# Rescheduling of the attention query tiles, the RG-LRU convolution and GELU pipeline, and the latent-query rounding across PE, ACT and DVE

A Trainium2 kernel in raw Bass, reviewed for correctness before it was run.

## The reference

~~~python
import math
import jax, jax.numpy as jnp
from jax import lax
import numpy as np
D_MODEL = 1024
BATCH = 1
SEQ = 256
DEPTH = 2
N_A_LAYERS = DEPTH // 2
N_B_LAYERS = DEPTH - N_A_LAYERS
N_DENSE_LAYERS = (DEPTH + 1) // 2
N_MOE_LAYERS = DEPTH // 2
N_META = 16
RG_BLOCK_WIDTH = 128
D_RNN = (4 * D_MODEL // 3) // RG_BLOCK_WIDTH * RG_BLOCK_WIDTH
N_RG_BLOCKS = D_RNN // RG_BLOCK_WIDTH
CONV_WIDTH = 4
RG_C = 8.0
N_HEADS = D_MODEL // 64
QK_NOPE = 64
QK_ROPE = 32
V_HEAD = 64
KV_LORA = D_MODEL // 4
Q_LORA = 3 * D_MODEL // 8
ROPE_THETA = 10000.0
Q_BLOCK = 128
D_FF = 3 * D_MODEL
N_EXPERTS = 8
TOP_K = 2
E_FF = 7 * D_MODEL // 2
RMS_EPS = 1e-6
kernel_name = "yoco_rglru_mla_moe_hybrid"
def rms_norm(x, gain):
    xf = x.astype(jnp.float32)
    y = xf * lax.rsqrt(jnp.mean(xf * xf, axis=-1, keepdims=True) + RMS_EPS) * gain.astype(jnp.float32)
    return y.astype(x.dtype)
def rope_tables(t_len):
    pos = jnp.arange(t_len, dtype=jnp.float32)
    inv = ROPE_THETA ** (-jnp.arange(0, QK_ROPE, 2, dtype=jnp.float32) / QK_ROPE)
    ang = pos[:, None] * inv[None, :]
    return jnp.cos(ang), jnp.sin(ang)
def apply_rope(x, cos, sin):
    xf = x.astype(jnp.float32)
    x1, x2 = jnp.split(xf, 2, axis=-1)
    out = jnp.concatenate([x1 * cos - x2 * sin, x2 * cos + x1 * sin], axis=-1)
    return out.astype(x.dtype)
def _lru_combine(e1, e2):
    a1, b1 = e1
    a2, b2 = e2
    return a1 * a2, a2 * b1 + b2
def rglru_block(u, w_in, conv_w, conv_b, ga_w, ga_b, gx_w, gx_b, lam, w_out):
    b, t, _ = u.shape
    y, xr = jnp.split(u @ w_in, 2, axis=-1)
    xp = jnp.pad(xr, ((0, 0), (CONV_WIDTH - 1, 0), (0, 0)))
    xc = conv_b + sum(xp[:, k:k + t] * conv_w[k] for k in range(CONV_WIDTH))
    xb = xc.reshape(b, t, N_RG_BLOCKS, RG_BLOCK_WIDTH)
    r = jax.nn.sigmoid(jnp.einsum('btnc,ncd->btnd', xb, ga_w).reshape(b, t, D_RNN) + ga_b)
    ig = jax.nn.sigmoid(jnp.einsum('btnc,ncd->btnd', xb, gx_w).reshape(b, t, D_RNN) + gx_b)
    log_a = -RG_C * r.astype(jnp.float32) * jax.nn.softplus(-lam.astype(jnp.float32))
    a = jnp.exp(log_a)
    bx = jnp.sqrt(-jnp.expm1(2.0 * log_a)) * (ig * xc).astype(jnp.float32)
    _, hs = lax.associative_scan(_lru_combine, (a, bx), axis=1)
    return (jax.nn.gelu(y) * hs.astype(u.dtype)) @ w_out
def shared_latent_kv(h, kv_norm, w_dkv, latent_norm, w_ukv, cos, sin):
    b, t, _ = h.shape
    u = rms_norm(h, kv_norm)
    ckv, k_rope = jnp.split(u @ w_dkv, [KV_LORA], axis=-1)
    ckv = rms_norm(ckv, latent_norm)
    kv = (ckv @ w_ukv).reshape(b, t, N_HEADS, QK_NOPE + V_HEAD)
    k_nope, v = jnp.split(kv, [QK_NOPE], axis=-1)
    k_rope = apply_rope(k_rope, cos, sin)
    return k_nope, k_rope, v
def mla_block(u, k_nope, k_rope, v, w_dq, q_norm, w_uq, w_o, cos, sin):
    b, t, _ = u.shape
    cq = rms_norm(u @ w_dq, q_norm)
    q = (cq @ w_uq).reshape(b, t, N_HEADS, QK_NOPE + QK_ROPE)
    q_nope, q_rope = jnp.split(q, [QK_NOPE], axis=-1)
    q_rope = apply_rope(q_rope, cos[:, None, :], sin[:, None, :])
    n_blk = -(-t // Q_BLOCK)
    pad = n_blk * Q_BLOCK - t
    padt = lambda z: jnp.pad(z, [(0, 0), (0, pad)] + [(0, 0)] * (z.ndim - 2))
    q_nope, q_rope, kn, kr, vv = padt(q_nope), padt(q_rope), padt(k_nope), padt(k_rope), padt(v)
    scale = (QK_NOPE + QK_ROPE) ** -0.5
    neg = jnp.finfo(jnp.float32).min
    outs = []
    for blk in range(n_blk):
        s0, e = blk * Q_BLOCK, (blk + 1) * Q_BLOCK
        s = (jnp.einsum('bqhd,bkhd->bhqk', q_nope[:, s0:e], kn[:, :e])
             + jnp.einsum('bqhr,bkr->bhqk', q_rope[:, s0:e], kr[:, :e])).astype(jnp.float32) * scale
        mask = jnp.arange(s0, e)[:, None] >= jnp.arange(e)[None, :]
        p = jax.nn.softmax(jnp.where(mask, s, neg), axis=-1).astype(vv.dtype)
        outs.append(jnp.einsum('bhqk,bkhd->bqhd', p, vv[:, :e]))
    o = jnp.concatenate(outs, axis=1)[:, :t].reshape(b, t, N_HEADS * V_HEAD)
    return o @ w_o
def swiglu(u, w_gate_up, w_down):
    g, up = jnp.split(u @ w_gate_up, 2, axis=-1)
    return (jax.nn.silu(g) * up) @ w_down
def moe_swiglu(u, router_w, router_b, w_gate_up, w_down):
    b, t, d = u.shape
    tok = u.reshape(b * t, d)
    logits = (tok @ router_w).astype(jnp.float32) + router_b.astype(jnp.float32)
    probs = jax.nn.softmax(logits, axis=-1)
    top_p, top_i = lax.top_k(probs, TOP_K)
    top_p = top_p / jnp.sum(top_p, axis=-1, keepdims=True)
    gate = jnp.sum(jax.nn.one_hot(top_i, N_EXPERTS, dtype=jnp.float32) * top_p[..., None], axis=1)
    y = jnp.zeros_like(tok)
    for ex in range(N_EXPERTS):
        y = y + gate[:, ex:ex + 1].astype(tok.dtype) * swiglu(tok, w_gate_up[ex], w_down[ex])
    return y.reshape(b, t, d)
def setup_inputs(seed: int = 0) -> dict:
    key = jax.random.key(seed)
    ks = iter(jax.random.split(key, 48))
    nrm = lambda shape, fan_in: jax.random.normal(next(ks), shape, jnp.float32) * (fan_in ** -0.5)
    gain = lambda shape: 1.0 + 0.02 * jax.random.normal(next(ks), shape, jnp.float32)
    small = lambda shape, s=0.02: s * jax.random.normal(next(ks), shape, jnp.float32)
    na, nb, nd, nm = N_A_LAYERS, N_B_LAYERS, N_DENSE_LAYERS, N_MOE_LAYERS
    a_c = jax.random.uniform(next(ks), (na, D_RNN), jnp.float32, 0.9, 0.999)
    a_base = a_c ** (1.0 / RG_C)
    lam = jnp.log(a_base) - jnp.log1p(-a_base)
    return {
        "x": jax.random.normal(next(ks), (BATCH, SEQ, D_MODEL), jnp.float32),
        "meta_tokens": jax.random.normal(next(ks), (N_META, D_MODEL), jnp.float32),
        "a_pre_norm": gain((na, D_MODEL)),
        "a_w_in": nrm((na, D_MODEL, 2 * D_RNN), D_MODEL),
        "a_conv_w": nrm((na, CONV_WIDTH, D_RNN), CONV_WIDTH),
        "a_conv_b": small((na, D_RNN)),
        "a_gate_a_w": nrm((na, N_RG_BLOCKS, RG_BLOCK_WIDTH, RG_BLOCK_WIDTH), RG_BLOCK_WIDTH),
        "a_gate_a_b": small((na, D_RNN)),
        "a_gate_x_w": nrm((na, N_RG_BLOCKS, RG_BLOCK_WIDTH, RG_BLOCK_WIDTH), RG_BLOCK_WIDTH),
        "a_gate_x_b": small((na, D_RNN)),
        "a_lambda": lam,
        "a_w_out": nrm((na, D_RNN, D_MODEL), D_RNN),
        "a_post_norm": gain((na, D_MODEL)),
        "kv_norm": gain((D_MODEL,)),
        "kv_w_dkv": nrm((D_MODEL, KV_LORA + QK_ROPE), D_MODEL),
        "kv_latent_norm": gain((KV_LORA,)),
        "kv_w_ukv": nrm((KV_LORA, N_HEADS * (QK_NOPE + V_HEAD)), KV_LORA),
        "b_pre_norm": gain((nb, D_MODEL)),
        "b_w_dq": nrm((nb, D_MODEL, Q_LORA), D_MODEL),
        "b_q_norm": gain((nb, Q_LORA)),
        "b_w_uq": nrm((nb, Q_LORA, N_HEADS * (QK_NOPE + QK_ROPE)), Q_LORA),
        "b_w_o": nrm((nb, N_HEADS * V_HEAD, D_MODEL), N_HEADS * V_HEAD),
        "b_post_norm": gain((nb, D_MODEL)),
        "f_pre_norm": gain((nd, D_MODEL)),
        "f_w_gate_up": nrm((nd, D_MODEL, 2 * D_FF), D_MODEL),
        "f_w_down": nrm((nd, D_FF, D_MODEL), D_FF),
        "f_post_norm": gain((nd, D_MODEL)),
        "m_pre_norm": gain((nm, D_MODEL)),
        "m_router_w": nrm((nm, D_MODEL, N_EXPERTS), D_MODEL),
        "m_router_b": small((nm, N_EXPERTS), 0.01),
        "m_w_gate_up": nrm((nm, N_EXPERTS, D_MODEL, 2 * E_FF), D_MODEL),
        "m_w_down": nrm((nm, N_EXPERTS, E_FF, D_MODEL), E_FF),
        "m_post_norm": gain((nm, D_MODEL)),
    }
def reference(x, meta_tokens,
              a_pre_norm, a_w_in, a_conv_w, a_conv_b, a_gate_a_w, a_gate_a_b, a_gate_x_w, a_gate_x_b,
              a_lambda, a_w_out, a_post_norm,
              kv_norm, kv_w_dkv, kv_latent_norm, kv_w_ukv,
              b_pre_norm, b_w_dq, b_q_norm, b_w_uq, b_w_o, b_post_norm,
              f_pre_norm, f_w_gate_up, f_w_down, f_post_norm,
              m_pre_norm, m_router_w, m_router_b, m_w_gate_up, m_w_down, m_post_norm):
    b = x.shape[0]
    h = jnp.concatenate([jnp.broadcast_to(meta_tokens.astype(x.dtype)[None], (b, N_META, x.shape[2])), x], axis=1)
    t = h.shape[1]
    cos, sin = rope_tables(t)
    k_nope = k_rope = v = None
    for layer in range(DEPTH):
        if layer < N_A_LAYERS:
            i = layer
            mix = rglru_block(rms_norm(h, a_pre_norm[i]), a_w_in[i], a_conv_w[i], a_conv_b[i],
                              a_gate_a_w[i], a_gate_a_b[i], a_gate_x_w[i], a_gate_x_b[i],
                              a_lambda[i], a_w_out[i])
            h = h + rms_norm(mix, a_post_norm[i])
        else:
            if layer == N_A_LAYERS:
                k_nope, k_rope, v = shared_latent_kv(h, kv_norm, kv_w_dkv, kv_latent_norm, kv_w_ukv, cos, sin)
            i = layer - N_A_LAYERS
            mix = mla_block(rms_norm(h, b_pre_norm[i]), k_nope, k_rope, v,
                            b_w_dq[i], b_q_norm[i], b_w_uq[i], b_w_o[i], cos, sin)
            h = h + rms_norm(mix, b_post_norm[i])
        j = layer // 2
        if layer % 2 == 0:
            ff = swiglu(rms_norm(h, f_pre_norm[j]), f_w_gate_up[j], f_w_down[j])
            h = h + rms_norm(ff, f_post_norm[j])
        else:
            ff = moe_swiglu(rms_norm(h, m_pre_norm[j]), m_router_w[j], m_router_b[j], m_w_gate_up[j], m_w_down[j])
            h = h + rms_norm(ff, m_post_norm[j])
    return h[:, N_META:]
_drawn_inputs = setup_inputs
def setup_inputs(seed=0):
    import zlib
    import numpy as np
    out = dict(_drawn_inputs(seed))
    spreads = {}
    factors = {'a_gate_a_b': 4.531, 'b_q_norm': 8.0, 'm_post_norm': 6.145}
    for name, (base, spread) in spreads.items():
        noise = np.random.default_rng([zlib.crc32(name.encode()), seed]).standard_normal(out[name].shape)
        drawn = base * np.exp(spread * noise) if base else spread * noise
        out[name] = __import__('jax').numpy.asarray(drawn.astype(out[name].dtype))
    for name, factor in factors.items():
        out[name] = (out[name] * factor).astype(out[name].dtype)
    return out
~~~

## The kernel before

This version passed the check below.

Parts that the change does not touch are left out, as marked.

~~~python
from contextlib import ExitStack
import numpy as np
import concourse.bass as bass
from concourse import mybir
ALU = mybir.AluOpType
ACT = mybir.ActivationFunctionType
F32 = mybir.dt.float32
F32R = mybir.dt.float32r
I32 = mybir.dt.int32
AX_X = mybir.AxisListType.X
P = 128
D = 1024
KD = D // P
META, SEQ = 16, 256
T = META + SEQ
XB = [(0, 128), (128, 128), (256, 16)]
TB = [(META, 128), (META + 128, 128)]
NB = len(TB)
KB = [(0, META)] + TB
KX = META + P + META + P
SW = 448
ALL, REAL = slice(0, T), slice(META, T)
RNN = 1280
RB = RNN // P
HB = RB // 2
CONV = 4
HEADS, NOPE, ROPE, VD = 16, 64, 32, 64
QK = NOPE + ROPE
LORA, QLORA = 256, 384
KL, KQ = LORA // P, QLORA // P
FF = 3072
KF = FF // P
NE, TOPK = 8, 2
EF = 3584
NT = 512
UT = EF // NT
KE = EF // P
EPS = 1e-6
CHUNK = 2048
RAW, SPLIT = 6, 3
LAG = 3
BANKS = 6
PARAM = {}
# ... lines 44 to 49 left out
NPARAM = _n
CONST = {}
# ... lines 52 to 56 left out
NCONST = _n
def chunk_plan():
# ... lines 59 to 61 left out
    plan += [("y", j, KD * 256) for j in range(1, RB // 2)]
    plan += [("a_out", j, RB * P) for j in range(KD)]
    for j in range(KF // 2):
        plan += [("f_gate", j, KD * 256), ("f_up", j, KD * 256)]
    plan += [("f_down", j, KD * 256) for j in range(12)]
    plan += [("dkv", 0, KD * LORA), ("dq", 0, KD * 256), ("dqr", 0, KD * (P + ROPE))]
    plan += [("ukv", j, KL * D) for j in range(2)]
    plan += [("uq", j, KQ * 4 * QK) for j in range(4)]
    plan += [("b_out", j, KD * 256) for j in range(4)]
    return plan
PLAN = chunk_plan()
CH = {(name, j): n for n, (name, j, _) in enumerate(PLAN)}
NC0 = len(PLAN)
EC = 4 * UT + KE // 2
PAIRED = CH[("dqr", 0)]
def landings(n):
    return n // RAW + 1 + (n >= PAIRED and n % RAW == PAIRED % RAW)
assert EC % RAW == 0 and EC % SPLIT == 0
TURNED = ((), (0, 1, 2), (3, 4, 5), (6, 7))
def tile_plan():
    plan = [("uT", c, "L") for c in range(KD)]
    def gates(half):
        return [(g, m, "A") for m in range(half * HB, half * HB + HB) for g in ("r", "i")]
    for j in range(4):
        plan += [("xr", 2 * j, "A"), ("xr", 2 * j + 1, "A")] + [("hT", c, "A") for c in TURNED[j]]
    plan += gates(0) + [("xr", 8, "A"), ("xr", 9, "A"), ("y", 0, "A"), ("y", 1, "A")] + gates(1)
    plan += [("y", m, "A") for m in range(2, RB)] + [("a_out", m, "A") for m in range(KD)]
    for j in range(KF // 2):
        plan += [("f_g", 2 * j, "V"), ("f_g", 2 * j + 1, "V"), ("f_u", 2 * j, "V"), ("f_u", 2 * j + 1, "V")]
    plan += [("f_down", m, "A") for m in range(KD)] + [("ckv", m, "V") for m in range(KL)]
    plan += [("cq", m, "V") for m in range(KQ)] + [("krope", 0, "V")]
    for half in range(2):
        plan += [("kn", 4 * half + m, "A") for m in range(4)] + [("v", (b, half), "A") for b in range(3)]
    def queries(g):
        return [("qn", 2 * g, "A"), ("qn", 2 * g + 1, "A"), ("qro", g, "V"), ("qsw", g, "V")]
    plan += queries(0) + queries(1)[0:2]
    for h in range(HEADS):
        plan += [("s", h, "V")]
        if h == 0:
            plan += queries(1)[2:4]
        if h % 4 == 1 and 1 <= h // 4 < 3:
            plan += queries(h // 4 + 1)
        if h >= LAG:
            plan += [("pt", h - LAG, "A")]
    plan += [("pt", h, "A") for h in range(HEADS - LAG, HEADS)]
    plan += [("b_out", m, "A") for m in range(KD)]
    return plan
TILES = tile_plan()
TN = {(name, j): n for n, (name, j, _) in enumerate(TILES)}
EMPTIED = [sum(x[2] == TILES[n][2] for x in TILES[:n + 1]) for n in range(len(TILES))]
NORMS = [("a", KD), ("ao", KD), ("f", KD), ("fo", KD), ("b", KD), ("ckv", KL), ("cq", KQ), ("bo", KD)]
NORM = {name: i for i, (name, _) in enumerate(NORMS)}
PARTS = [("a", KD), ("f", KD), ("kv", KD), ("b", KD), ("ckv", KL), ("cq", KQ), ("o", KD)]
PART = {name: sum(k for _, k in PARTS[:i]) for i, (name, _) in enumerate(PARTS)}
NORMED = {name: n - PART["ckv"] for name, n in PART.items()}
WIDE = {"cq": REAL, "bo": REAL}
UPS = 4
UP_BANKS = (((0, 1), (2, 3)), ((4, 5), (0, 1)), ((2, 3), (4, 5)), ((0,), (1,)))
SLOTS = 2 * NE * P
ZEROED = 16 * 2 * (2 * NE + 1)
GELUS = [(0, 8), (8, RB)]
ADDED = {name: (i + 1) * (KD - 2) for i, name in enumerate(("ao", "f", "fo", "b", "bo"))}
RES = {"ao": 0, "fo": KD, "bo": 2 * KD}
SQ = {"f": 0, "b": KD, "m": 2 * KD}
def pieces(name, k, src, dst):
    if name == "dqr":
        q = k * P
        s = src[:, q:q + k * ROPE].rearrange("p (k n) -> p k n", k=k)
        d = dst[:, q:q + k * 3 * ROPE].rearrange("p (k n) -> p k n", k=k)
        h = ROPE // 2
        return [(dst[:, 0:q], src[:, 0:q]), (d[:, :, 0:h], s[:, :, h:ROPE]), (d[:, :, h:ROPE], s[:, :, 0:h]),
                (d[:, :, ROPE:2 * ROPE], s), (d[:, :, 2 * ROPE:3 * ROPE], s)]
    if name == "uq":
        s = src[:, 0:k * 4 * QK].rearrange("p (k h n) -> p k h n", k=k, h=4)
        d = dst[:, 0:k * 512].rearrange("p (k m) -> p k m", k=k)
# ... lines 137 to 150 left out
def yoco_kernel(nc, w, params, consts, gain_rows, x_tok, out):
    with ExitStack() as ctx:
        def sb(name, shape, dt=F32, stack=None):
            return (stack or ctx).enter_context(nc.sbuf_tensor(name, shape, dt))
        def sem(name):
            return ctx.enter_context(nc.semaphore(name))
# ... lines 157 to 165 left out
        banks = [ctx.enter_context(nc.psum_tensor(f"bank{i}", [P, 512], F32)) for i in range(8)]
# ... lines 167 to 222 left out
        SC = [(0, META, META + P), (META + P + 16, 0, KX)]
# ... lines 224 to 241 left out
        x_slots = nc.dram_tensor("x_slots", (SLOTS + P, D), F32, kind="Internal").ap()
        y_slots = nc.dram_tensor("y_slots", (SLOTS + P, D), F32, kind="Internal").ap()
# ... lines 244 to 332 left out
        TURNS, SILUS, MULTS = [8, 16, 24, 28], [4, 12, 20, 26], [8, 16, 24, 28]
# ... lines 334 to 336 left out
        def _(pe):
# ... lines 338 to 498 left out
            def turn_probs(h):
                pe.wait_ge(prob_done, h + 1)
                ps = bank_of("pt", h)
                p = s_sb[:, h % 4, :]
                for i, c in enumerate((0, SC[1][0] + META, SC[1][0] + META + P + META, P)):
                    last = nc.tensor.transpose(ps[:, P * i:P * i + P], p[:, c:c + P], ident)
                mark(last, ("tile", TN[("pt", h)]))
            def weigh(h):
                ps = banks[6 + h // 2 % 2]
                if h % 2 == 0 and h >= 4:
                    pe.wait_ge(act_lo, PART["o"] + h // 2 - 1)
                pe.wait_ge(emptied["A"], EMPTIED[TN[("pt", h)]])
# ... lines 511 to 516 left out
                mark(last, ("weighed", h))
            pe.wait_ge(act_lo, PART["cq"] + KQ)
            def queries(g, parts=(0, 1, 2, 3)):
                wc = chunk("uq", g)
                for i in parts:
                    name, m = (("qn", 2 * g), ("qn", 2 * g + 1), ("qro", g), ("qsw", g))[i]
                    columns_tile(name, m, wc, P * i, (cq_hi, cq_lo), KQ, P, *([("chunk", CH[("uq", g)])] if i == 3 else []),
                                 at=REAL)
            queries(0)
            queries(1, (0, 1))
            for h in range(HEADS):
                g = h // 4
                if h % 4 == 0:
                    pe.wait_ge(emptied["A"], EMPTIED[TN[("qn", 2 * g + 1)]])
                    pe.wait_ge(qrope_done, g + 1)
                    pe.wait_ge(krope_copied, 3)
                scores(h)
                if h == 0:
                    queries(1, (2, 3))
                if h % 4 == 1 and 1 <= g < 3:
                    queries(g + 1)
                if h >= LAG:
                    turn_probs(h - LAG)
                if h > LAG:
                    weigh(h - LAG - 1)
            for h in range(HEADS - LAG, HEADS):
                turn_probs(h)
                weigh(h - 1)
            weigh(HEADS - 1)
            for j in range(4):
                wc = chunk("b_out", j)
                for m in (2 * j, 2 * j + 1):
                    columns_tile("b_out", m, wc, P * (m % 2), u, KD, P, *([("chunk", CH[("b_out", j)])] if m % 2 else []),
                                 need=None if m else "o", at=REAL)
            sum_added("bo", REAL)
            sum_emptied("bo", "b_out", KD - 1, sq[:, KD - 1, REAL])
            def keep_busy(n):
                for _ in range(n):
                    nc.tensor.matmul(banks[4][:, :], ident, con[:, 0:NT], start=True, stop=True)
            pe.wait_ge(gw_done, 1)
            keep_busy(4)
            zeros = cn("mask1")[:, 0:NB * NE]
            nc.tensor.matmul(banks[6][:, 0:NB * NE], ones, zeros, start=True, stop=False)
            for k in range(KD):
                pe.wait_ge(res_done, RES["bo"] + k + 1)
                for b, (t0, n) in enumerate(TB):
                    last = nc.tensor.transpose(banks[2 * b + k // 4][:, P * (k % 4):P * (k % 4) + P],
                                               hT[:, k, t0:t0 + n], ident)
                    if k % 4 == 3:
                        mark(last, ("h_tok", b, k // 4))
                for b, (t0, n) in enumerate(TB):
                    nc.tensor.matmul(banks[6][:, NE * b:NE * b + NE], hT[:, k, t0:t0 + n], gw[:, k, :],
                                     start=False, stop=False)
            last = nc.tensor.matmul(banks[6][:, 0:NB * NE], ones, zeros, start=False, stop=True)
            mark(last, "logits")
            keep_busy(5)
            pe.wait_ge(assigned, 1)
            a = rt[:, 0, :]
            nc.tensor.matmul(banks[7][:, 0:NB * NE], cn("tri"), a, start=True, stop=False)
            mark(nc.tensor.matmul(banks[7][:, NE:NB * NE], ones, a[:, 0:NE], start=False, stop=True), "positions")
            nc.tensor.matmul(banks[6][:, 0:NE], ones, a[:, 0:NE], start=True, stop=False)
            mark(nc.tensor.matmul(banks[6][:, 0:NE], ones, a[:, NE:NB * NE], start=False, stop=True), "totals")
            pe.wait_ge(u_done, 2 * NB)
            pe.wait_ge(sel_done, 1)
            for k in range(KD):
# ... lines 582 to 839 left out
        def _(act):
# ... lines 841 to 871 left out
            def root(name):
# ... lines 873 to 875 left out
                nc.scalar.activation(rstd[:, i % 2, c], banks[6 + i % 2][:, c], ACT.Sqrt, bias=eps,
                                     scale=1.0 / (kn * P)).then_inc(root_taken, 1)
            def rounded(name, dst, src, kn, at=ALL):
                for k in range(kn):
                    act.wait_ge(norm_f32, NORMED[name] + k + 1)
                    nc.scalar.copy(dst[:, k, at], src[:, k, at]).then_inc(act_hi, 1)
            primed = [0]
            def prime(func):
                c = 224 + primed[0]
                nc.scalar.activation(small[0:1, c:c + 1], eps[0:1, :], func)
# ... lines 886 to 903 left out
            act.wait_ge(lam_abs, 1)
            nc.scalar.activation(lt[2], lt[1], ACT.Exp, scale=-1.0).then_inc(lam_exp, 1)
            def take_xr(j):
                for m in (2 * j, 2 * j + 1):
                    ps = at_tile(act, "xr", m)
                    nc.scalar.activation(xc[:, m, :], ps[:, 0:T], ACT.Identity, bias=pr("conv_b", m),
                                         scale=pr("conv_w", RB * (CONV - 1) + m))
                    nc.scalar.copy(xr_gy[:, m, CONV - 1:], ps[:, 0:T]).then_inc(emptied["A"], 1)
            def round_conv(j):
                for m in (2 * j, 2 * j + 1):
                    act.wait_ge(conv_done, m + 1)
                    nc.scalar.copy(xc_hi[:, m, :], xc[:, m, :]).then_inc(xc_hi_done, 1)
            def take_y(j):
                for m in (2 * j, 2 * j + 1):
                    empty("y", m, xr_gy[:, m, 0:T])
# ... lines 919 to 923 left out
            def decay(half):
# ... lines 925 to 928 left out
                    nc.scalar.activation(th[:, m % HB, :], r_la[:, m, :], ACT.Tanh, scale=c8[:, m:m + 1])
                for m in range(half * HB, half * HB + HB):
                    last = nc.scalar.activation(r_la[:, m, :], r_la[:, m, :], ACT.Exp, scale=c8[:, m:m + 1])
                last.then_inc(a_ready, 1)
            def roots(half):
                act.wait_ge(root_in, half + 1)
                nc.scalar.activation(th, th, ACT.Sqrt, scale=-1.0).then_inc(root_done, 1)
            for j in range(4):
                ahead(CH[("xr", j)] + 2)
                take_xr(j)
                for c in TURNED[j]:
                    empty("hT", c, hT[:, c, :])
                if j:
                    round_conv(j - 1)
            prime(ACT.Sigmoid)
            round_conv(3)
            take_gates(0)
            ahead(CH[("xr", 4)] + 2)
            decay(0)
            take_xr(4)
            ahead(CH[("gx", 1)])
            roots(0)
            round_conv(4)
            take_y(0)
            prime(ACT.Sigmoid)
            ahead(CH[("y", 1)])
            take_gates(1)
            ahead(CH[("y", 2)])
            decay(1)
            take_y(1)
            ahead(CH[("y", 3)])
            roots(1)
            take_y(2)
            ahead(CH[("y", 4)])
            take_y(3)
            for m0, m1 in GELUS:
                if m0 == 8:
                    ahead(CH[("a_out", 1)])
                    take_y(4)
                y = xr_gy[:, m0:m1, 0:T]
                act.wait_ge(emptied["A"], EMPTIED[TN[("y", m1 - 1)]])
                nc.scalar.activation(y, y, ACT.Gelu_apprx_tanh).then_inc(gelu_done, 1)
            for m in range(RB):
                act.wait_ge(z_f32, m + 1)
                nc.scalar.copy(xc_hi[:, m, :], xc[:, m, :]).then_inc(z_hi, 1)
            prime(ACT.Sqrt)
            for m in range(KD):
                ahead(CH[("a_out", m)] + 2)
                empty_squared("a_out", m, mix[:, m, :], sq[:, m, :])
            root("ao")
            ahead(CH[("f_gate", 1)])
            split_blocks([(u_hi, "f_pre", ALL)], res_done, RES["ao"])
            root("f")
            ahead(CH[("f_up", 1)])
            prime(ACT.Silu)
            def f_round(m):
                act.wait_ge(f_h_done, m + 1)
                nc.scalar.copy(hid_hi[:, m, :], f_h[:, m % 4, :]).then_inc(fhi_done, 1)
            for j in range(KF // 2):
                ahead(CH[("f_gate", j)] + 2)
# ... lines 989 to 996 left out
            f_round(KF - 1)
            prime(ACT.Sqrt)
            for q in range(KD // 2):
                for r in range(3):
# ... lines 1001 to 1004 left out
            ahead(CH[("dqr", 0)])
            split_blocks([(u_hi, "kv_norm", ALL), (ub_hi, "b_pre", REAL)], res_done, RES["fo"])
            root("b")
            ahead(CH[("ukv", 0)])
            for n, (src, part) in enumerate([(ckv[:, k, :], ALL) for k in range(KL)] +
                                          [(cq[:, k, REAL], REAL) for k in range(KQ)]):
                if n == KL + 2:
                    ahead(CH[("ukv", 1)])
                act.wait_ge(emptied["V"], EMPTIED[TN[("ckv", 0)]] + n)
                nc.scalar.activation(sq[:, n, part], src, ACT.Square).then_inc(latent_sq, 1)
            root("ckv")
            rounded("ckv", ckv_hi, ckv, KL)
            act.wait_ge(krope_done, 1)
            root("cq")
            prime(ACT.Exp)
            rounded("cq", cq_hi, cq, KQ, REAL)
            for half in range(2):
                ahead(CH[("ukv", half)] + 2)
                for m in range(4 * half, 4 * half + 4):
                    ps = at_tile(act, "kn", m)
                    for i in range(2):
                        last = nc.scalar.copy(k_parts(kT[0:NOPE, 2 * m + i, :]),
                                              ps[NOPE * i:NOPE * i + NOPE, 0:KX].rearrange("p (a n) -> p a n", a=2))
                    last.then_inc(emptied["A"], 1)
                c = slice(512 * half, 512 * half + 512)
                ps = at_tile(act, "v", (0, half))
                if half == 0:
                    act.wait_ge(mask_done, 1)
                nc.scalar.copy(v_meta[0:META, 0, c], ps[0:META, :])
                nc.scalar.copy(v_meta[32:32 + META, 1, c], ps[0:META, :]).then_inc(emptied["A"], 1)
                for b in range(NB):
                    empty("v", (b + 1, half), v_tok[:, b, c])
            def take_queries(g):
                ahead(CH[("uq", g)])
                for m in (2 * g, 2 * g + 1):
                    ps = at_tile(act, "qn", m)
                    i = 2 * (m % 2)
                    nc.scalar.copy(qT[g % 2][0:NOPE, i, :], ps[0:NOPE, REAL])
                    nc.scalar.copy(qT[g % 2][0:NOPE, i + 1, :], ps[NOPE:P, REAL]).then_inc(emptied["A"], 1)
            take_queries(0)
            ahead(CH[("uq", 1)])
            take_queries(1)
            for h in range(HEADS + LAG + 2):
                if h < HEADS:
                    act.wait_ge(emptied["V"], EMPTIED[TN[("s", h)]])
                    for b in range(NB):
                        c, _, kn = SC[b]
                        i = 3 * (h % 4) + b
                        last = nc.scalar.activation(s_sb[:, h % 4, c:c + kn], s_sb[:, h % 4, c:c + kn], ACT.Exp,
                                                    bias=nbias[:, i:i + 1], scale=-1.0, accum_out=rsum[:, i:i + 1])
                    last.then_inc(exp_done, 1)
                if h % 4 == 1 and 1 <= h // 4 < 3:
                    take_queries(h // 4 + 1)
                if h % 4 == 3:
                    ahead(CH[("uq", 0)] + h // 4 + 2)
                if LAG <= h < HEADS + LAG:
                    t = h - LAG
                    ps = at_tile(act, "pt", t)
                    if t >= 2:
                        at(act, "weighed", t - 2)
                    nc.scalar.copy(pT[:, t % 2, :], ps[:, :]).then_inc(emptied["A"], 1)
                if LAG + 1 < h <= HEADS + LAG and h % 2 == LAG % 2:
                    k = (h - LAG - 2) // 2
                    at(act, "weighed", 2 * k + 1)
                    nc.scalar.copy(u_hi[:, k, REAL], banks[6 + k % 2][:, 0:SEQ]).then_inc(act_hi, 1)
            prime(ACT.Sqrt)
            act.wait_ge(zeroed, ZEROED)
            def split(it, c, free):
                slot = (NC0 + c) % RAW
                act.wait_ge(landed[slot], it * (16 * EC // RAW) + 16 * landings(NC0 + c))
                free()
                nc.scalar.copy(w_hi[(NC0 + c) % SPLIT][:], raw[slot][:]).then_inc(hi_done, 1)
            for j in range(4):
                ahead(CH[("b_out", j)] + 2)
                if j >= 2:
                    split(0, j - 2, lambda: slot_free(act, NC0 + j - 2))
                for m in (2 * j, 2 * j + 1):
                    empty_squared("b_out", m, mix[:, m, REAL], sq[:, m, REAL], REAL)
            root("bo")
            for half in range(2):
# ... lines 1085 to 1097 left out
            act.wait_ge(logit_gap, 1)
            nc.scalar.activation(gap, gap, ACT.Exp).then_inc(gap_exp, 1)
            prime(ACT.Silu)
            def take_x(bank, half):
# ... lines 1102 to 1109 left out
            def expert(it):
# ... lines 1111 to 1132 left out
                for n in range(2):
                    nc.scalar.copy(y_exp[:, NT * n:NT * n + NT], banks[4 + n][:, :]).then_inc(y_done, 1)
            with act.Fori(0, rounds) as r:
                with act.Fori(0, NE) as e:
# ... lines 1137 to 1146 left out
        def _(dve):
# ... lines 1148 to 1176 left out
            def normalise(parts, r):
                blocks = [(p, k) for p in parts for k in range(p[6])]
                for i in range(len(blocks) + 2):
# ... lines 1180 to 1182 left out
                    if i >= 2:
                        (name, lo, hi, dst, src, gain, _, at), k = blocks[i - 2]
                        dve.wait_ge(act_hi, PART[name] + k + 1)
                        nc.vector.tensor_tensor(lo[:, k, at], dst[:, k, at], hi[:, k, at].bitcast(F32),
                                                ALU.subtract).then_inc(act_lo, 1)
            def residual_split(name, gain, parts, n):
                r = reciprocal_of_root(name)
                for k in range(KD + 2):
# ... lines 1191 to 1196 left out
                    if k >= 2:
                        for i, (lo, hi, g, at) in enumerate(parts):
                            dve.wait_ge(act_hi, n + len(parts) * (k - 2) + i + 1)
                            nc.vector.scalar_tensor_tensor(out=lo[:, k - 2, at], in0=hT[:, k - 2, at], scalar=pr(g, k - 2),
                                                           in1=hi[:, k - 2, at].bitcast(F32), op0=ALU.mult,
                                                           op1=ALU.subtract).then_inc(act_lo, 1)
            def residual(name, gain):
                c = WIDE.get(name, ALL)
# ... lines 1205 to 1228 left out
            for c in range(KD):
                ps = at_tile(dve, "uT", c)
                dve.wait_ge(act_hi, c + 1)
                nc.vector.scalar_tensor_tensor(out=u_lo[:, c, :], in0=ps[:, 0:T], scalar=pr("a_pre", c),
                                               in1=u_hi[:, c, :].bitcast(F32), op0=ALU.mult, op1=ALU.subtract)                    .then_inc(act_lo, 1)
            link(nc.vector.memset(xr_gy[:, :, 0:CONV - 1], 0.0))
            ahead(1)
# ... lines 1236 to 1239 left out
            nc.vector.reciprocal(lt[3], lt[3]).then_inc(lam_ratio, 1)
            def conv(m):
                dve.wait_ge(emptied["A"], EMPTIED[TN[("xr", m)]])
                for k in range(CONV - 1):
                    ins = nc.vector.scalar_tensor_tensor(out=xc[:, m, :], in0=xr_gy[:, m, k:k + T],
                                                         scalar=pr("conv_w", RB * k + m), in1=xc[:, m, :],
                                                         op0=ALU.mult, op1=ALU.add)
                    if k < CONV - 2:
                        link(ins)
                ins.then_inc(conv_done, 1)
            def conv_low(m):
                dve.wait_ge(xc_hi_done, m + 1)
                nc.vector.tensor_tensor(xc_lo[:, m, :], xc[:, m, :], xc_hi[:, m, :].bitcast(F32), ALU.subtract)\
                    .then_inc(xc_lo_done, 1)
            def gate_input(half):
                hs = slice(half * HB, half * HB + HB)
                dve.wait_ge(emptied["A"], EMPTIED[TN[("i", half * HB + HB - 1)]])
                nc.vector.tensor_tensor(ig[:, hs, :], ig[:, hs, :], xc[:, hs, :], ALU.mult).then_inc(gated, 1)
                dve.wait_ge(gated, half + 1)
            def root_input(half):
                hs = slice(half * HB, half * HB + HB)
                dve.wait_ge(a_ready, half + 1)
                link(nc.vector.tensor_tensor(xc[:, hs, :], r_la[:, hs, :], r_la[:, hs, :], ALU.mult))
                nc.vector.scalar_tensor_tensor(out=th, in0=xc[:, hs, :], scalar=1.0, in1=th, op0=ALU.add,
                                               op1=ALU.mult).then_inc(root_in, 1)
            def scan(half):
                hs = slice(half * HB, half * HB + HB)
                dve.wait_ge(root_done, half + 1)
                nc.vector.tensor_tensor(ig[:, hs, :], ig[:, hs, :], th, ALU.mult).then_inc(th_used, 1)
                dve.wait_ge(th_used, half + 1)
                for i in range(half * HB, half * HB + HB):
                    last = nc.vector.tensor_tensor_scan(xc[:, i, :], r_la[:, i, :], ig[:, i, :], 0.0,
                                                        ALU.mult, ALU.add)
                last.then_inc(scan_done, 1)
            for j in range(4):
                ahead(CH[("xr", j)] + 2)
                conv(2 * j)
                conv(2 * j + 1)
                if j:
                    conv_low(2 * j - 2)
                    conv_low(2 * j - 1)
            conv_low(6)
            conv_low(7)
            ahead(CH[("xr", 4)] + 2)
            gate_input(0)
            root_input(0)
            conv(8)
            conv(9)
            ahead(CH[("gx", 1)])
            conv_low(8)
            conv_low(9)
            ahead(CH[("y", 1)])
            scan(0)
            ahead(CH[("y", 2)])
            gate_input(1)
            root_input(1)
            ahead(CH[("y", 3)])
            scan(1)
            ahead(CH[("y", 4)])
            dve.wait_ge(scan_done, 2)
            for g, (m0, m1) in enumerate(GELUS):
                dve.wait_ge(gelu_done, g + 1)
                for m in range(m0, m1):
                    nc.vector.tensor_tensor(xc[:, m, :], xc[:, m, :], xr_gy[:, m, 0:T], ALU.mult).then_inc(z_f32, 1)
                if m0 == 0:
                    ahead(CH[("a_out", 1)])
            for m in range(RB):
                dve.wait_ge(z_hi, m + 1)
                nc.vector.tensor_tensor(xc_lo[:, m, :], xc[:, m, :], xc_hi[:, m, :].bitcast(F32), ALU.subtract)\
                    .then_inc(z_lo, 1)
            for m in range(KD):
                ahead(CH[("a_out", m)] + 2)
            residual_split("ao", "a_post", [(u_lo, u_hi, "f_pre", ALL)], PART["f"])
            ahead(CH[("f_gate", 1)])
            r = reciprocal_of_root("f")
            def f_low(m):
                dve.wait_ge(fhi_done, m + 1)
                nc.vector.tensor_tensor(hid_lo[:, m, :], f_h[:, m % 4, :], hid_hi[:, m, :].bitcast(F32), ALU.subtract)\
                    .then_inc(flo_done, 1)
            for j in range(KF // 2):
# ... lines 1320 to 1341 left out
            for q in range(KD // 2):
                for r in range(3):
                    ahead(CH[("f_down", 3 * q + r)] + 2)
            residual_split("fo", "f_post", [(u_lo, u_hi, "kv_norm", ALL), (ub_lo, ub_hi, "b_pre", REAL)], PART["kv"])
            nc.vector.memset(ckv_hi[:, :, T:].bitcast(F32), 0.0)
            nc.vector.memset(ckv_lo[:, :, T:].bitcast(F32), 0.0).then_inc(pads_zeroed, 1)
# ... lines 1348 to 1352 left out
            for m in range(2):
                ps = at_tile(dve, "cq", m)
                nc.vector.tensor_tensor(cq[:, m, REAL], ps[:, REAL], r[:, REAL], ALU.mult).then_inc(emptied["V"], 1)
            ahead(CH[("ukv", 0)])
            ps = at_tile(dve, "cq", 2)
            nc.vector.tensor_tensor(cq[:, 2, REAL], ps[:, REAL], r[:, REAL], ALU.mult).then_inc(emptied["V"], 1)
            normalise([("ckv", ckv_lo, ckv_hi, ckv, ckv, "latent", KL, ALL)], reciprocal_of_root("ckv"))
            ps = at_tile(dve, "krope", 0)
# ... lines 1361 to 1366 left out
            ahead(CH[("ukv", 1)])
            normalise([("cq", cq_lo, cq_hi, cq, cq, "q_norm", KQ, REAL)], reciprocal_of_root("cq"))
            ahead(CH[("ukv", 0)] + 2)
            ahead(CH[("ukv", 1)] + 2)
# ... lines 1371 to 1377 left out
            dve.wait_ge(krope_copied, 1)
            def rotate_queries(g):
                ahead(CH[("uq", g)])
                ps = at_tile(dve, "qro", g)
                nc.vector.tensor_tensor(rope_a[:, REAL], ps[:, REAL], cn("cos")[:, REAL], ALU.mult)\
                    .then_inc(emptied["V"], 1)
                ps = at_tile(dve, "qsw", g)
                nc.vector.tensor_tensor(rope_b[:, REAL], ps[:, REAL], cn("sin")[:, REAL], ALU.mult)\
                    .then_inc(emptied["V"], 1)
                dve.wait_ge(emptied["V"], EMPTIED[TN[("qsw", g)]])
                link(nc.vector.tensor_tensor(rope_a[:, REAL], rope_a[:, REAL], rope_b[:, REAL], ALU.add))
                for i in range(4):
                    last = nc.vector.tensor_copy(qT[g % 2][NOPE:QK, i, :], rope_a[ROPE * i:ROPE * i + ROPE, REAL])
                last.then_inc(qrope_done, 1)
            rotate_queries(0)
            ahead(CH[("uq", 1)])
            for h in range(HEADS + LAG + 3):
                if h < HEADS:
                    if h >= 4:
                        at(dve, "tile", TN[("pt", h - 4)])
                    i = 3 * (h % 4)
                    ps = at_tile(dve, "s", h)
                    for b in range(NB):
                        c, _, kn = SC[b]
                        last = nc.vector.tensor_tensor_reduce(s_sb[:, h % 4, c:c + kn], ps[:, c:c + kn], s_mask[:, c:c + kn],
                                                              -(QK ** -0.5), 3.0e38, ALU.add, ALU.min,
                                                              nbias[:, i + b:i + b + 1])
                    last.then_inc(emptied["V"], 1)
                if h == 0:
                    rotate_queries(1)
                if h % 4 == 1 and 1 <= h // 4 < 3:
                    rotate_queries(h // 4 + 1)
                if 1 <= h < HEADS + 1:
                    t = h - 1
                    i = 3 * (t % 4)
                    dve.wait_ge(exp_done, t + 1)
                    link(nc.vector.reciprocal(rcp[:, i:i + NB], rsum[:, i:i + NB]))
                    for b in range(NB):
                        c, _, kn = SC[b]
                        last = nc.vector.tensor_scalar(s_sb[:, t % 4, c:c + kn], s_sb[:, t % 4, c:c + kn],
                                                       rcp[:, i + b:i + b + 1], None, ALU.mult)
                    last.then_inc(prob_done, 1)
                if h % 4 == 3:
                    ahead(CH[("uq", 0)] + h // 4 + 2)
                if LAG + 2 < h <= HEADS + LAG + 1 and h % 2 == (LAG + 1) % 2:
                    k = (h - LAG - 3) // 2
                    dve.wait_ge(act_hi, PART["o"] + k + 1)
                    nc.vector.tensor_tensor(u_lo[:, k, REAL], banks[6 + k % 2][:, 0:SEQ],
                                            u_hi[:, k, REAL].bitcast(F32), ALU.subtract).then_inc(act_lo, 1)
            for j in range(4):
                ahead(CH[("b_out", j)] + 2)
            def split(it, c):
                dve.wait_ge(hi_done, it * EC + (NC0 + c + 1))
                s = (NC0 + c) % SPLIT
                nc.vector.tensor_tensor(w_lo[s][:], raw[(NC0 + c) % RAW][:], w_hi[s][:].bitcast(F32), ALU.subtract)\
                    .then_inc(lo_done, 1)
            a_, lg, p_, o1, o2, pos, t_, v_ = (rt[:, k, :] for k in range(8))
            cols = rt[:, 9, :]
            m1, i1, m2, i2, s_, c_ = (cols[:, NB * k:NB * k + NB] for k in range(6))
            def v3(x):
                return x.rearrange("p (b e) -> p b e", b=NB)
# ... lines 1439 to 1453 left out
            link(ins)
            for m_, i_, o_, from_ in ((m1, i1, o1, lg), (m2, i2, o2, p_)):
                link(nc.vector.tensor_reduce(m_, v3(from_), AX_X, ALU.max))
                for b in range(NB):
# ... lines 1458 to 1465 left out
            nc.vector.tensor_tensor(a_, o1, o2, ALU.add).then_inc(assigned, 1)
            nc.vector.tensor_tensor(gap, m2, m1, ALU.subtract).then_inc(logit_gap, 1)
            at(dve, "positions")
            link(nc.vector.tensor_copy(pos, banks[7][:, 0:NB * NE]))
# ... lines 1470 to 1499 left out
            def form_gates():
# ... lines 1501 to 1504 left out
                link(nc.vector.reciprocal(gate[:, 0:NB], s_))
                nc.vector.tensor_tensor(m1, i2, gate[:, 0:NB], ALU.mult).then_inc(gates_done, 1)
            form_gates()
            def take_x(n, pair):
                for k in range(KD):
                    if k % 4 == 0:
                        dve.wait_ge(x_hi_done, n * KD + (k + 4))
                    nc.vector.scalar_tensor_tensor(
                        out=x_lo[:, k, :], in0=pair[k // 4][:, P * (k % 4):P * (k % 4) + P], scalar=pr("m_pre", k),
                        in1=x_hi[:, k, :].bitcast(F32), op0=ALU.mult, op1=ALU.subtract).then_inc(x_lo_done, 1)
            take_x(0, banks[4:6])
            dve.wait_ge(rounds_ready, 1)
# ... lines 1517 to 1564 left out
_WEIGHTS = ["a_w_in", "a_gate_a_w", "a_gate_x_w", "a_w_out", "kv_w_dkv", "kv_w_ukv", "b_w_dq", "b_w_uq", "b_w_o",
            "f_w_gate_up", "f_w_down", "m_w_gate_up", "m_w_down"]
_VECTORS = {"a_pre": "a_pre_norm", "conv_b": "a_conv_b", "ga_b": "a_gate_a_b", "gx_b": "a_gate_x_b",
# ... lines 1568 to 1570 left out
def shape_constants():
# ... lines 1572 to 1579 left out
    put("expert", np.tile(np.arange(NE) + NE, 3)[None, :])
# ... lines 1581 to 1588 left out
    put("cos", np.tile(cos, (P // half, 1)))
    put("sin", np.tile(np.concatenate([-sin, sin]), (P // ROPE, 1)))
    return c
def kernel(**inputs):
# ... lines 1593 to 1609 left out
    aps = {n: nc.dram_tensor(f"in_{n}", a.shape, F32, kind="ExternalInput").ap() for n, a in arrays.items()}
    out = nc.dram_tensor("out_0", (SEQ, D), F32, kind="ExternalOutput").ap()
# ... lines 1612 to 1615 left out
~~~

## The change

The change shortens stalls between the engines without altering any arithmetic. Query projections for groups 1 to 3 move to heads 3 and 7, and the weight splits they need are made earlier. The GELU and the high/low split of z are cut into four pieces, so that the a_out operands are ready while the last y tiles are still being produced. Rounding of the convolution and of the latent queries moves to places where ACT would otherwise wait, and the PE runs fewer filler matmuls during routing.

~~~diff
--- before.py
+++ after.py
@@ -96,12 +96,12 @@
         return [("qn", 2 * g, "A"), ("qn", 2 * g + 1, "A"), ("qro", g, "V"), ("qsw", g, "V")]
     plan += queries(0) + queries(1)[0:2]
     for h in range(HEADS):
         plan += [("s", h, "V")]
-        if h == 0:
+        if h == 3:
             plan += queries(1)[2:4]
-        if h % 4 == 1 and 1 <= h // 4 < 3:
-            plan += queries(h // 4 + 1)
+        if h in (3, 7):
+            plan += queries(h // 4 + 2)
         if h >= LAG:
             plan += [("pt", h - LAG, "A")]
     plan += [("pt", h, "A") for h in range(HEADS - LAG, HEADS)]
     plan += [("b_out", m, "A") for m in range(KD)]
@@ -118,9 +118,9 @@
 UPS = 4
 UP_BANKS = (((0, 1), (2, 3)), ((4, 5), (0, 1)), ((2, 3), (4, 5)), ((0,), (1,)))
 SLOTS = 2 * NE * P
 ZEROED = 16 * 2 * (2 * NE + 1)
-GELUS = [(0, 8), (8, RB)]
+GELUS = [(0, 4), (4, 6), (6, 8), (8, RB)]
 ADDED = {name: (i + 1) * (KD - 2) for i, name in enumerate(("ao", "f", "fo", "b", "bo"))}
 RES = {"ao": 0, "fo": KD, "bo": 2 * KD}
 SQ = {"f": 0, "b": KD, "m": 2 * KD}
 def pieces(name, k, src, dst):
@@ -530,12 +530,12 @@
                     pe.wait_ge(emptied["A"], EMPTIED[TN[("qn", 2 * g + 1)]])
                     pe.wait_ge(qrope_done, g + 1)
                     pe.wait_ge(krope_copied, 3)
                 scores(h)
-                if h == 0:
+                if h == 3:
                     queries(1, (2, 3))
-                if h % 4 == 1 and 1 <= g < 3:
-                    queries(g + 1)
+                if h in (3, 7):
+                    queries(g + 2)
                 if h >= LAG:
                     turn_probs(h - LAG)
                 if h > LAG:
                     weigh(h - LAG - 1)
@@ -568,9 +568,9 @@
                     nc.tensor.matmul(banks[6][:, NE * b:NE * b + NE], hT[:, k, t0:t0 + n], gw[:, k, :],
                                      start=False, stop=False)
             last = nc.tensor.matmul(banks[6][:, 0:NB * NE], ones, zeros, start=False, stop=True)
             mark(last, "logits")
-            keep_busy(5)
+            keep_busy(2)
             pe.wait_ge(assigned, 1)
             a = rt[:, 0, :]
             nc.tensor.matmul(banks[7][:, 0:NB * NE], cn("tri"), a, start=True, stop=False)
             mark(nc.tensor.matmul(banks[7][:, NE:NB * NE], ones, a[:, 0:NE], start=False, stop=True), "positions")
@@ -934,14 +934,15 @@
                 act.wait_ge(root_in, half + 1)
                 nc.scalar.activation(th, th, ACT.Sqrt, scale=-1.0).then_inc(root_done, 1)
             for j in range(4):
                 ahead(CH[("xr", j)] + 2)
+                if j:
+                    round_conv(j - 1)
                 take_xr(j)
                 for c in TURNED[j]:
                     empty("hT", c, hT[:, c, :])
-                if j:
-                    round_conv(j - 1)
             prime(ACT.Sigmoid)
+            ahead(CH[("xr", 4)])
             round_conv(3)
             take_gates(0)
             ahead(CH[("xr", 4)] + 2)
             decay(0)
@@ -957,21 +958,31 @@
             decay(1)
             take_y(1)
             ahead(CH[("y", 3)])
             roots(1)
-            take_y(2)
-            ahead(CH[("y", 4)])
-            take_y(3)
-            for m0, m1 in GELUS:
-                if m0 == 8:
-                    ahead(CH[("a_out", 1)])
-                    take_y(4)
+            def gelu(g):
+                m0, m1 = GELUS[g]
                 y = xr_gy[:, m0:m1, 0:T]
                 act.wait_ge(emptied["A"], EMPTIED[TN[("y", m1 - 1)]])
                 nc.scalar.activation(y, y, ACT.Gelu_apprx_tanh).then_inc(gelu_done, 1)
-            for m in range(RB):
-                act.wait_ge(z_f32, m + 1)
-                nc.scalar.copy(xc_hi[:, m, :], xc[:, m, :]).then_inc(z_hi, 1)
+            def round_z(g):
+                for m in range(*GELUS[g]):
+                    act.wait_ge(z_f32, m + 1)
+                    nc.scalar.copy(xc_hi[:, m, :], xc[:, m, :]).then_inc(z_hi, 1)
+            gelu(0)
+            ahead(CH[("y", 4)])
+            take_y(2)
+            gelu(1)
+            round_z(0)
+            ahead(CH[("a_out", 0)])
+            take_y(3)
+            gelu(2)
+            round_z(1)
+            round_z(2)
+            ahead(CH[("a_out", 1)])
+            take_y(4)
+            gelu(3)
+            round_z(3)
             prime(ACT.Sqrt)
             for m in range(KD):
                 ahead(CH[("a_out", m)] + 2)
                 empty_squared("a_out", m, mix[:, m, :], sq[:, m, :])
@@ -1013,12 +1024,11 @@
                 act.wait_ge(emptied["V"], EMPTIED[TN[("ckv", 0)]] + n)
                 nc.scalar.activation(sq[:, n, part], src, ACT.Square).then_inc(latent_sq, 1)
             root("ckv")
             rounded("ckv", ckv_hi, ckv, KL)
+            ahead(CH[("uq", 0)])
             act.wait_ge(krope_done, 1)
             root("cq")
-            prime(ACT.Exp)
-            rounded("cq", cq_hi, cq, KQ, REAL)
             for half in range(2):
                 ahead(CH[("ukv", half)] + 2)
                 for m in range(4 * half, 4 * half + 4):
                     ps = at_tile(act, "kn", m)
@@ -1033,17 +1043,20 @@
                 nc.scalar.copy(v_meta[0:META, 0, c], ps[0:META, :])
                 nc.scalar.copy(v_meta[32:32 + META, 1, c], ps[0:META, :]).then_inc(emptied["A"], 1)
                 for b in range(NB):
                     empty("v", (b + 1, half), v_tok[:, b, c])
+                if half == 0:
+                    rounded("cq", cq_hi, cq, KQ, REAL)
+                    prime(ACT.Exp)
             def take_queries(g):
                 ahead(CH[("uq", g)])
                 for m in (2 * g, 2 * g + 1):
                     ps = at_tile(act, "qn", m)
                     i = 2 * (m % 2)
                     nc.scalar.copy(qT[g % 2][0:NOPE, i, :], ps[0:NOPE, REAL])
                     nc.scalar.copy(qT[g % 2][0:NOPE, i + 1, :], ps[NOPE:P, REAL]).then_inc(emptied["A"], 1)
             take_queries(0)
-            ahead(CH[("uq", 1)])
+            ahead(CH[("uq", 2)])
             take_queries(1)
             for h in range(HEADS + LAG + 2):
                 if h < HEADS:
                     act.wait_ge(emptied["V"], EMPTIED[TN[("s", h)]])
@@ -1052,11 +1065,11 @@
                         i = 3 * (h % 4) + b
                         last = nc.scalar.activation(s_sb[:, h % 4, c:c + kn], s_sb[:, h % 4, c:c + kn], ACT.Exp,
                                                     bias=nbias[:, i:i + 1], scale=-1.0, accum_out=rsum[:, i:i + 1])
                     last.then_inc(exp_done, 1)
-                if h % 4 == 1 and 1 <= h // 4 < 3:
-                    take_queries(h // 4 + 1)
-                if h % 4 == 3:
+                if h in (3, 7):
+                    take_queries(h // 4 + 2)
+                if h == 5 or h % 4 == 3 and h > 8:
                     ahead(CH[("uq", 0)] + h // 4 + 2)
                 if LAG <= h < HEADS + LAG:
                     t = h - LAG
                     ps = at_tile(act, "pt", t)
@@ -1272,13 +1285,14 @@
                                                         ALU.mult, ALU.add)
                 last.then_inc(scan_done, 1)
             for j in range(4):
                 ahead(CH[("xr", j)] + 2)
-                conv(2 * j)
-                conv(2 * j + 1)
                 if j:
                     conv_low(2 * j - 2)
                     conv_low(2 * j - 1)
+                conv(2 * j)
+                conv(2 * j + 1)
+            ahead(CH[("xr", 4)])
             conv_low(6)
             conv_low(7)
             ahead(CH[("xr", 4)] + 2)
             gate_input(0)
@@ -1296,18 +1310,27 @@
             ahead(CH[("y", 3)])
             scan(1)
             ahead(CH[("y", 4)])
             dve.wait_ge(scan_done, 2)
-            for g, (m0, m1) in enumerate(GELUS):
+            def gate_z(g):
                 dve.wait_ge(gelu_done, g + 1)
-                for m in range(m0, m1):
+                for m in range(*GELUS[g]):
                     nc.vector.tensor_tensor(xc[:, m, :], xc[:, m, :], xr_gy[:, m, 0:T], ALU.mult).then_inc(z_f32, 1)
-                if m0 == 0:
-                    ahead(CH[("a_out", 1)])
-            for m in range(RB):
-                dve.wait_ge(z_hi, m + 1)
-                nc.vector.tensor_tensor(xc_lo[:, m, :], xc[:, m, :], xc_hi[:, m, :].bitcast(F32), ALU.subtract)\
-                    .then_inc(z_lo, 1)
+            def z_low(g):
+                for m in range(*GELUS[g]):
+                    dve.wait_ge(z_hi, m + 1)
+                    nc.vector.tensor_tensor(xc_lo[:, m, :], xc[:, m, :], xc_hi[:, m, :].bitcast(F32), ALU.subtract)\
+                        .then_inc(z_lo, 1)
+            gate_z(0)
+            gate_z(1)
+            z_low(0)
+            ahead(CH[("a_out", 0)])
+            gate_z(2)
+            z_low(1)
+            z_low(2)
+            ahead(CH[("a_out", 1)])
+            gate_z(3)
+            z_low(3)
             for m in range(KD):
                 ahead(CH[("a_out", m)] + 2)
             residual_split("ao", "a_post", [(u_lo, u_hi, "f_pre", ALL)], PART["f"])
             ahead(CH[("f_gate", 1)])
@@ -1389,9 +1412,9 @@
                 for i in range(4):
                     last = nc.vector.tensor_copy(qT[g % 2][NOPE:QK, i, :], rope_a[ROPE * i:ROPE * i + ROPE, REAL])
                 last.then_inc(qrope_done, 1)
             rotate_queries(0)
-            ahead(CH[("uq", 1)])
+            ahead(CH[("uq", 2)])
             for h in range(HEADS + LAG + 3):
                 if h < HEADS:
                     if h >= 4:
                         at(dve, "tile", TN[("pt", h - 4)])
@@ -1402,12 +1425,8 @@
                         last = nc.vector.tensor_tensor_reduce(s_sb[:, h % 4, c:c + kn], ps[:, c:c + kn], s_mask[:, c:c + kn],
                                                               -(QK ** -0.5), 3.0e38, ALU.add, ALU.min,
                                                               nbias[:, i + b:i + b + 1])
                     last.then_inc(emptied["V"], 1)
-                if h == 0:
-                    rotate_queries(1)
-                if h % 4 == 1 and 1 <= h // 4 < 3:
-                    rotate_queries(h // 4 + 1)
                 if 1 <= h < HEADS + 1:
                     t = h - 1
                     i = 3 * (t % 4)
                     dve.wait_ge(exp_done, t + 1)
@@ -1416,9 +1435,13 @@
                         c, _, kn = SC[b]
                         last = nc.vector.tensor_scalar(s_sb[:, t % 4, c:c + kn], s_sb[:, t % 4, c:c + kn],
                                                        rcp[:, i + b:i + b + 1], None, ALU.mult)
                     last.then_inc(prob_done, 1)
-                if h % 4 == 3:
+                if h == 3:
+                    rotate_queries(1)
+                if h in (3, 7):
+                    rotate_queries(h // 4 + 2)
+                if h == 5 or h % 4 == 3 and h > 8:
                     ahead(CH[("uq", 0)] + h // 4 + 2)
                 if LAG + 2 < h <= HEADS + LAG + 1 and h % 2 == (LAG + 1) % 2:
                     k = (h - LAG - 3) // 2
                     dve.wait_ge(act_hi, PART["o"] + k + 1)
~~~

## The check

The check is the build for the chip, then a run in the instruction-level simulator with its race detector on. The run must end, and the outputs must be finite and agree with the reference within bounds. The ways it can end:

A. it passes
B. a data race: two accesses to the same memory (SBUF, PSUM or DRAM) that nothing orders, a PSUM bank conflict among them
C. a semaphore race: a wait that different increments can meet, or an increment or clear that is not ordered with a wait and can change what the wait sees
D. deadlock or hang: instructions wait on each other for ever, whether the build finds the cycle, the simulator stops, or the run times out
E. NaN or inf turns up in an output or on the way
F. wrong values: finite, but they differ from the reference by more than the check allows
G. a read of memory that was never written or still holds another tile's data, or an access out of bounds
H. the build refuses the kernel: no space, an operand or instruction that the hardware rules do not allow, or a check of the builder such as low-precision accumulation
I. the chip stops the program with an error

## The review, before the run

**Tile plan against the engines' order.** From qn0 the plan now reads qn0 qn1 qro0 qsw0 qn2 qn3 s0 s1 s2 s3 qro1 qsw1 qn4 qn5 qro2 qsw2 pt0 s4 pt1 s5 pt2 s6 pt3 s7 qn6 qn7 qro3 qsw3 pt4.
- PE issues `scores(3)`, `queries(1, (2, 3))`, `queries(2)`, `turn_probs(0)`, which is the same order.
- DVE empties qro0 qsw0 s0–s3 qro1 qsw1 qro2 qsw2 s4–s7 qro3 qsw3.
- ACT empties qn0–qn5, pt0–pt3, qn6, qn7, pt4.
- Both match their letters, so the `EMPTIED` counts hold.

**Bank reuse, six tiles back.**
- qro1 needs qn2, emptied by `take_queries(1)` before the loop.
- qn4, qn5, qro2 and qsw2 need s0 to s3.
- pt0 needs qro1. DVE reaches it at h=3 after `exp_done` 3, which ACT gives at h=2.
- pt1 needs qn4, emptied by ACT at h=3.
- qn6 needs pt1, qro3 needs pt2, and pt4 needs pt3 (ACT at h=6).
- No cycle appears.

**`qT[g % 2]`.** Group 2 overwrites `qT[0]` right after `scores(3)`. Both writers wait for tiles the PE issues after `scores(3)`. Matmuls complete in program order (the Trainium skill, "TensorE: Matmul & The Clock Gate"). Group 3 after `scores(7)` is the same case. PE still waits for `qrope_done` g+1 and for qn 2g+1 at h = 4, 8, 12.

**Weight splits.** With SPLIT=3, chunk n waits for PE to finish chunk n-3.
- `ahead(uq 2)` needs ukv 1, finished before the queries.
- At h=5, `63 + 1 + 2` gives uq 3 by the inferred numbering, and it needs uq 0.
- At h=11, b_out 0 needs uq 1, released by qsw1 at h=3.
- ACT and DVE use the same condition, `h == 5 or h % 4 == 3 and h > 8`.
- PE needs uq 2 at h=3 and uq 3 at h=7; both are split by then.
- `ahead(xr 4)` should need only xr 3, whose tiles ACT has already taken. This assumes the hidden plan lines place ga 0 and gx 0 between them, which the other `ahead` calls bear out.
- `ahead(a_out 0)` needs y 2, taken by `take_y(2)`.

**Convolution.** ACT's `round_conv(j-1)` waits for convs that DVE ends in trip j-1. Those need only `take_xr(j-1)`. DVE's `conv_low` in trip j then follows `round_conv(j-1)`. There is no circle.

**GELU pieces.**
- `round_z(0)` waits for `z_f32` 4, from `gate_z(0)`. That needs gelu 1 and DVE's `ahead(y 4)`; ACT issues both first.
- `gate_z(1)` needs gelu 2, issued before `round_z(0)`.
- `z_low(0)` needs `z_hi` 4. `gate_z(2)` follows `ahead(a_out 0)` and gelu 3.
- Totals stay at ten for `z_f32`, `z_hi` and `z_lo`.
- `xc_hi` and `xc_lo` are rewritten only after the gate tiles were emptied. The slices in flight are disjoint by m.

**Latent queries.** DVE now stops in `normalise(cq)` until ACT has drained half 0 of kn and v.
- That half needs ukv 0 split low (`ahead(ukv 0)`, before cq 2), ckv low, krope emptied, and `mask_done`.
- The first three precede the stop. `mask_done` cannot come from DVE's later hidden lines: there DVE already waited for ACT's half-1 split, so the old kernel would have hung.
- `ahead(uq 0)` needs dqr finished. That happens with the krope tile, which ACT awaited here anyway.
- The order of `act_hi` stays ckv, cq, o.

**Least trusted place.** `rotate_queries(1)` and `rotate_queries(2)` now run back to back. The four copies that read `rope_a` have no semaphore before `rope_a` is rewritten. Formerly a pass through PE (`qrope_done`, then an s tile) ordered them.
- This is only write-after-read on one in-order engine. The same-engine hazard in the Trainium skill, "VectorE: DVE Perf Modes", is read-after-write.
- `decay` already does the like on ACT: Tanh reads `r_la[:, m, :]`, then Exp overwrites it with no wait, and that version passed.
- The previous writes of `rope_a` and `rope_b` are waited for, by `link` and by `emptied["V"]`.

**Numerics.** Every operation and operand is unchanged. `keep_busy(2)` only drops filler writes to bank 4.

Chances: A 82, B 8, C 1, D 5, E 1, F 1, G 1, H 1, I 0.
Forecast: A.

## The result

The version failed with a data race.

~~~text
RaceCondition: Single-core race (core 0)
WRITE(rope_a) without proper synchronization with prior op READ(rope_a) which is DVE instruction #401, but this WRITE is only synchronized with DVE instructions through #400.
Prior Instruction I-7879 : DVE TensorCopy wait:S[dve_step]>=39 out=[dt.float32@qT_odd_set+65536:[[1024, 32], [1, 256]]] in=[dt.float32@rope_a_set+16:[[272, 32], [1, 256]]] 
Current Instruction I-7884 : DVE TensorTensor wait:S[pe_done]>=169 out=[dt.float32@rope_a_set+16:[[272, 128], [1, 256]]] in=[dt.float32@bank4_set+16:[[512, 128], [1, 256]], dt.float32@con_set+970:[[1498, 128], [1, 256]]] op=AluOpType.mult  update:S[emptied_by_dve]++1
~~~

## The repair

A later version passed the same check. Against the failing version:

~~~diff
--- before.py
+++ after.py
@@ -1396,18 +1396,20 @@
                                     pr("m_pre")[:, :, None].to_broadcast([P, KD, NE]), ALU.mult)
             nc.vector.tensor_scalar(weight, cn("expert")[:, 0:NB * NE], -1.0, 3.0 * NE, ALU.mult, ALU.add)
             nc.vector.tensor_scalar(first, cn("expert")[:, 0:NB * NE], -float(NE), float(P), ALU.add, ALU.mult)\
                 .then_inc(gw_done, 1)
             link(nc.vector.memset(s_sb[:, :, META + P:SC[1][0]], 0.0))
             dve.wait_ge(krope_copied, 1)
             def rotate_queries(g):
                 ahead(CH[("uq", g)])
                 ps = at_tile(dve, "qro", g)
+                if g:
+                    dve.wait_ge(qrope_done, g)
                 nc.vector.tensor_tensor(rope_a[:, REAL], ps[:, REAL], cn("cos")[:, REAL], ALU.mult)\
                     .then_inc(emptied["V"], 1)
                 ps = at_tile(dve, "qsw", g)
                 nc.vector.tensor_tensor(rope_b[:, REAL], ps[:, REAL], cn("sin")[:, REAL], ALU.mult)\
                     .then_inc(emptied["V"], 1)
                 dve.wait_ge(emptied["V"], EMPTIED[TN[("qsw", g)]])
                 link(nc.vector.tensor_tensor(rope_a[:, REAL], rope_a[:, REAL], rope_b[:, REAL], ALU.add))
                 for i in range(4):
                     last = nc.vector.tensor_copy(qT[g % 2][NOPE:QK, i, :], rope_a[ROPE * i:ROPE * i + ROPE, REAL])
~~~

## Why

**The lines.** The change put two calls next to each other in DVE's head loop, both taken at h=3:

- `if h == 3:` then `rotate_queries(1)`
- `if h in (3, 7):` then `rotate_queries(h // 4 + 2)`, which is group 2.

All groups share one `rope_a`. A call ends with four copies out of it. Only the last one signals, with `last.then_inc(qrope_done, 1)`, and the printed DVE code has no wait for that count. The next call begins by writing `rope_a` with the cosine product.

**Matching the message.**

- The prior read writes `qT_odd_set+65536`. With a row of 1024, that is partition 64, which is `NOPE`, at column 0. It covers 32 partitions and reads `rope_a` from partition 0. So it is the copy with i = 0 of an odd group.
- Only group 1 is odd and has a group after it, so the write belongs to group 2.
- The bank agrees. Counting through the tile plan, krope is tile 125 and kn and v end at 139. Group 0 takes 140–143, qn2 and qn3 take 144–145, s0–s3 take 146–149, qro1 and qsw1 take 150–151, and qn4 and qn5 take 152–153. Then qro2 is 154, and 154 mod 6 is 4, the `bank4` of the message. The modulus is inferred from `BANKS = 6`.

**Why nothing orders the pair.** The first copy waits for `dve_step` 39, which by inference the linked add raises. That covers DVE through #400. The copies start at #401.

The write waits only for `pe_done` 169, its own tile. PE issues that tile after `scores(3)`. PE's last `qrope_done` wait before then is at h=0, for 1, so it vouches for group 0 only. PE's wait for 2 comes at h=4.

**Why the old version was ordered.** Rotations 1, 2 and 3 ran at h = 0, 5 and 9. Before each, DVE had taken s0, s4 or s8. PE had issued `scores(0)`, `scores(4)` or `scores(8)` only after waiting for `qrope_done` 1, 2 or 3. The new placement removed that path for group 2.

Group 1 at h=3 still has it through s0. Group 3 at h=7 has no PE wait for `qrope_done` 3 before it. DVE does wait at h=5 for `exp_done` 5, though, which follows the s4 reduction issued after group 2's copies. By the checker's "through" counting that should cover it. No run isolates this.

**The repair.** It adds `if g:` and `dve.wait_ge(qrope_done, g)` before the cosine product, and nothing else. Group g−1's last copy raises the count to g. Group 2 therefore waits for 2, and all four copies of group 1 lie within what is then synchronized. The signal comes from earlier DVE work, so it cannot deadlock. This is a real ordering, not a way round the checker.

The repair touches no other line of the change. The query order, GELU pieces, convolution order, latent rounding and `keep_busy(2)` all stay in the version that passed.

**Not settled.** The evidence does not show why ACT's Tanh and Exp over `r_la`, with no wait printed between them, were accepted. It also does not show what instruction I-7883 is.

## On a chip

Probably only the checker objects here: in the held-instruction model of the Trainium skill's "VectorE: DVE Perf Modes" page, the product starts only when every earlier Vector instruction has finished. Its output starts in quadrant 0 while the copies wrote from partition 64 (quadrant 2), and its `con` input starts in quadrant 0 while the last copy read from partition 96. This rests on that model, which the page says no vendor document describes, and on no other Vector instruction lying between; nothing was run on a chip.

## The review in hindsight

The review named the exact cause under "Least trusted place": groups 1 and 2 back to back, the copies reading `rope_a` without a semaphore, and the lost pass through PE. It then gave the race 8 and forecast A.

The step that went wrong is "This is only write-after-read on one in-order engine." It assumed, without checking, that the race detector takes DVE program order as enough for a write after a read. The support offered was that the skill page's measured hazard is read-after-write, which says nothing of what the checker accepts, and `decay`, which is ACT code; the result shows that it does not carry over to this pair.

The printed DVE code pointed the other way. `gate_input` reads `xc[:, hs, :]` and then executes `dve.wait_ge(gated, half + 1)`, a wait for DVE's own instruction. The next DVE work, `root_input`, overwrites that same `xc` slice, while `ig` is not read again until `scan`. That is a same-engine write-after-read guarded by a semaphore on the very engine in question.

No other check of the review was contradicted: the repaired version keeps every line of the change and passes.

## What to carry to other kernels

When calls that share a scratch buffer are moved closer together, look for the wait that separated the last reader of one call from the first writer of the next. It may have run through another engine's work that no longer lies between them. Do not count DVE program order as that wait: this checker rejected a write after a read between two DVE instructions. A precedent from another engine's code does not settle the question.
